# A change to a kernel

A Trainium2 kernel in raw Bass. Each change is traced through the code before it is run; then its result is given, and at the end why.

## The inputs

From the reference program:

~~~python
D_MODEL = 1024
BATCH = 1
SEQ = 256
DEPTH = 2
CHUNK = 64
N_MIXERS = 2
N_SSM_LAYERS = (DEPTH + N_MIXERS - 1) // N_MIXERS
N_ATTN_LAYERS = DEPTH // N_MIXERS
SSM_GROUP = 16
SSM_GROUPS = D_MODEL // SSM_GROUP
SSM_STATE = 64
DT_MIN = 1e-3
DT_MAX = 1e-1
DIFF_HEAD_DIM = 64
DIFF_HEADS = D_MODEL // (2 * DIFF_HEAD_DIM)
V_HEAD_DIM = 2 * DIFF_HEAD_DIM
ROPE_THETA = 10000.0
Q_BLOCK = 128
N_EXPERT_GROUPS = 4
EXPERTS_PER_GROUP = 8
TOP_K = 2
D_EXPERT = D_MODEL // 4
EPS = 1e-6
kernel_name = "hybrid_s5_diffattn_hiermoe_stream"
_drawn_inputs = setup_inputs
def setup_inputs(seed: int = 0) -> dict:
    key = jax.random.key(seed)
    ks = jax.random.split(key, 32)
    f32 = jnp.float32
    def nrm(k, shape, scale):
        return jax.random.normal(k, shape, f32) * scale
    NA, NB, L = N_SSM_LAYERS, N_ATTN_LAYERS, DEPTH
    G, P, HG = SSM_GROUPS, SSM_STATE, SSM_GROUP
    NG, NE, F = N_EXPERT_GROUPS, EXPERTS_PER_GROUP, D_EXPERT
    D = D_MODEL
    n_idx = jnp.arange(P, dtype=f32)
    return {
        'x': nrm(ks[0], (BATCH, SEQ, D), 1.0),
        'norm_mix_g': 1.0 + nrm(ks[1], (L, D), 0.02),
        'norm_ffn_g': 1.0 + nrm(ks[2], (L, D), 0.02),
        'final_norm_g': 1.0 + nrm(ks[3], (D,), 0.02),
        'ssm_w_in': nrm(ks[4], (NA, D, D), D ** -0.5),
        'ssm_lam_re': -0.5 + nrm(ks[5], (NA, G, P), 0.01),
        'ssm_lam_im': math.pi * n_idx + nrm(ks[6], (NA, G, P), 0.01),
        'ssm_log_dt': jax.random.uniform(ks[7], (NA, G), f32, math.log(DT_MIN), math.log(DT_MAX)),
        'ssm_b_re': nrm(ks[8], (NA, G, P, HG), (0.5 / HG) ** 0.5),
        'ssm_b_im': nrm(ks[9], (NA, G, P, HG), (0.5 / HG) ** 0.5),
        'ssm_c_re': nrm(ks[10], (NA, G, HG, P), (0.5 / P) ** 0.5),
        'ssm_c_im': nrm(ks[11], (NA, G, HG, P), (0.5 / P) ** 0.5),
        'ssm_d': nrm(ks[12], (NA, D), 1.0),
        'ssm_w_glu': nrm(ks[13], (NA, D, 2 * D), D ** -0.5),
        'attn_w_qkv': nrm(ks[14], (NB, D, 3 * D), D ** -0.5),
        'attn_lambda_q1': nrm(ks[15], (NB, DIFF_HEAD_DIM), 0.1),
        'attn_lambda_k1': nrm(ks[16], (NB, DIFF_HEAD_DIM), 0.1),
        'attn_lambda_q2': nrm(ks[17], (NB, DIFF_HEAD_DIM), 0.1),
        'attn_lambda_k2': nrm(ks[18], (NB, DIFF_HEAD_DIM), 0.1),
        'attn_subln_g': 1.0 + nrm(ks[19], (NB, V_HEAD_DIM), 0.02),
        'attn_w_o': nrm(ks[20], (NB, D, D), D ** -0.5),
        'moe_w_router_group': nrm(ks[21], (L, D, NG), D ** -0.5),
        'moe_b_router_group': nrm(ks[22], (L, NG), 0.01),
        'moe_w_router_expert': nrm(ks[23], (L, D, NG, NE), D ** -0.5),
        'moe_b_router_expert': nrm(ks[24], (L, NG, NE), 0.01),
        'moe_w_gate': nrm(ks[25], (L, NG, NE, D, F), D ** -0.5),
        'moe_w_up': nrm(ks[26], (L, NG, NE, D, F), D ** -0.5),
        'moe_w_down': nrm(ks[27], (L, NG, NE, F, D), F ** -0.5),
    }
def setup_inputs(seed=0):
    import zlib
    import numpy as np
    out = dict(_drawn_inputs(seed))
    spreads = {}
    factors = {'final_norm_g': 3.013, 'ssm_lam_re': 8.0, 'attn_subln_g': 3.108}
    for name, (base, spread) in spreads.items():
        noise = np.random.default_rng([zlib.crc32(name.encode()), seed]).standard_normal(out[name].shape)
        drawn = base * np.exp(spread * noise) if base else spread * noise
        out[name] = __import__('jax').numpy.asarray(drawn.astype(out[name].dtype))
    for name, factor in factors.items():
        out[name] = (out[name] * factor).astype(out[name].dtype)
    return out
~~~

## The kernel

This version passes the check below. Parts that the changes do not touch are left out, as marked.

~~~python
import math
from contextlib import ExitStack
import numpy as np
import concourse.bass as bass
from concourse import mybir
F32 = mybir.dt.float32
I32 = mybir.dt.int32
BF16 = mybir.dt.bfloat16
ALU = mybir.AluOpType
ACT = mybir.ActivationFunctionType
AX = mybir.AxisListType
P = 128
# ... lines 13 to 15 left out
KD = D // P
EPS = 1e-6
SB = 4
M = T // SB
PAIRS = 32
PC = 32
OCT = 8
SEG = 8
# ... lines 24 to 29 left out
NQ = E // QE
# ... lines 31 to 36 left out
LATE = 8
SPLIT = 9
# ... lines 39 to 42 left out
C_ID = 0
# ... lines 44 to 48 left out
C_ROPE = C_SKIP + PC
# ... lines 50 to 54 left out
def slot_plan():
    dense = range(6 * NQ, 6 * NQ + 16)
    order, used, plan = [(s, None) for s in TURNS] + [(SPLIT, None), (SPLIT1, None)], list(DENSE), []
    for i in range(2 * 6 * NQ + 8):
        at = next(n for n, (s, _) in enumerate(order) if not (s == LATE and i in dense) and not (s == SPLIT and i >= 6 * NQ) and not (s == SPLIT1 and i <= 6 * NQ + 16))
        if i == 6 * NQ + 16:
            at = next(n for n, (s, _) in enumerate(order) if s == LATE)
        if i == 6 * NQ + 17:
            at = next(n for n, (s, _) in enumerate(order) if s == SPLIT1)
# ... lines 64 to 89 left out
def spread(ap, axis, n):
    a = ap.unsqueeze(axis)
    shape = list(a.shape)
    shape[axis] = n
    return a.to_broadcast(shape)
def build(nc, a, out):
    with ExitStack() as ctx:
# ... lines 97 to 99 left out
        def sem(name):
            return ctx.enter_context(nc.semaphore(name))
# ... lines 102 to 110 left out
        small = sb("small", [P, 64])
        cum = [sb(f"cum{l}", [P, 17 + 9 * l], I32) for l in range(2)]
        work = sb("work", [P, 18560])
        ps = ctx.enter_context(nc.psum_tensor("ps", [P, 8, 512], F32))
        ident = con[:, C_ID:C_ID + P]
        before = con[:, C_BEFORE:C_ONES].bitcast(BF16)
        ones = con[:, C_ONES:C_MINUS].bitcast(BF16)
        minus = con[:, C_MINUS:C_SLOT].bitcast(BF16)
        def part(off, n):
            return work[:, off:off + n]
        Fw = part(0, 4096).rearrange("p (r c) -> p r c", r=PAIRS)
        W2 = part(4096, 8192).rearrange("p (i r c) -> p i r c", i=2, r=PAIRS)
        X = part(12288, 64 * M).rearrange("p (i l r h) -> p i l r h", i=2, l=SEG, r=PAIRS)
# ... lines 124 to 131 stand in the diff
        bb0 = part(o, 1024)
        o += 1024
# ... lines 134 to 138 left out
        U4 = gains[:].rearrange("p a n -> p (a n)").rearrange("p (r m) -> p r m", r=PAIRS)
        gT = part(0, 2048).rearrange("p (c t) -> p c t", c=KD)
        bb1 = xr[:, 1, :, :].rearrange("p k q -> p (k q)")
# ... lines 142 to 148 stand in the diff
        Bb = pre[:, 5120:6144].rearrange("p (i r c) -> p i r c", i=2, r=PAIRS)
        Cn = pre[:, 6144:7168].rearrange("p (i c s) -> p i c s", i=2, c=KD)
        Cc = pre[:, 7168:8192].rearrange("p (i r c) -> p i r c", i=2, r=PAIRS)
        Cb = pre[:, 8192:10240].rearrange("p (i r c) -> p i r c", i=2, r=PAIRS)
        Xs = [pre[:, 6144 + 1024 * n:7168 + 1024 * n].rearrange("p (i r m) -> p i r m", i=2, r=OCT) for n in range(PAIRS // OCT)]
        t1 = pre[:, 10240:10752]
# ... lines 155 to 167 stand in the diff
        GLU_AT = ((0, 3), (1, 2))
        GLU_OUT = (4, 6, 0, 2)
# ... lines 170 to 224 left out
        at = part(9216, 512)
# ... lines 226 to 236 left out
        s_d = sem("d_in")
        s_con, s_x, s_lam, s_bc, s_router, s_gain0, s_gains, s_gain, s_att = (
            sem(n) for n in ("con_in", "x_in", "lam_in", "bc_in", "router_in", "gain0_in", "gains_in", "gain_in", "att_in"))
        landed = [sem(f"landed{u}") for u in range(SLOTN)]
        out_done = sem("out_done")
        dstep, pstep = sem("dve_steps"), sem("pool_steps")
        squares, var_ready, root_ready, normed = (sem(n) for n in ("squares", "var_ready", "root_ready", "normed"))
        hT_psum, hT_ready, hT_late = sem("hT_psum"), sem("hT_ready"), sem("hT_late")
        g_psum, g_kept = sem("g_psum"), sem("g_kept")
        h_back, p0_ready, p1_ready, r1_done, r2_done = (sem(n) for n in ("h_back", "p0_ready", "p1_ready", "r1_done", "r2_done"))
        mixed = sem("mixed")
# ... lines 248 to 263 stand in the diff
        logits_done, gate_sub, gate_exp, mask_ready, pos_done, cum_ready = (
            sem(n) for n in ("logits_done", "gate_sub", "gate_exp", "mask_ready", "pos_done", "cum_ready"))
        sel_ready, scw_ready, gathered, xg_low, xg_high = (
            sem(n) for n in ("sel_ready", "scw_ready", "gathered", "xg_low", "xg_high"))
        gate_done, gu_done, sil_ready, hid_ready, turned = (
            sem(n) for n in ("gate_done", "gu_done", "sil_ready", "hid_ready", "turned"))
        down_done, y0_ready, y1_ready, scat0, scat1 = (
            sem(n) for n in ("down_done", "y0_ready", "y1_ready", "scat0", "scat1"))
        back_ready, x_new, x_free = sem("back_ready"), sem("x_new"), sem("x_free")
        w_kept, hi_ready, rest_ready, mid_ready, split_ready = (
            sem(n) for n in ("w_kept", "hi_ready", "rest_ready", "mid_ready", "split_ready"))
        x_late, rope_ready = sem("x_late"), sem("rope_ready")
        qkv_done, qkv_kept, v_kept, qk_turned, qkT_ready = (
            sem(n) for n in ("qkv_done", "qkv_kept", "v_kept", "qk_turned", "qkT_ready"))
        lam_sum, lam_exp = sem("lam_sum"), sem("lam_exp")
        scores_done, peak_ready, exp_ready, att_ready, att_turned, attT_ready, av_done = (
            sem(n) for n in ("scores_done", "peak_ready", "exp_ready", "att_ready", "att_turned", "attT_ready", "av_done"))
        osq, ovar, oroot, o_ready, o_turned, oT_ready, wo_done = (
            sem(n) for n in ("osq", "ovar", "oroot", "o_ready", "o_turned", "oT_ready", "wo_done"))
        final_ready = sem("final_ready")
# ... lines 284 to 306 left out
            return eng.value_load(cum[1][0:1, 17 + q:18 + q], min_val=0, max_val=MAXPASS * NQ)
        def qkv_bank(tt, c):
# ... lines 309 to 321 stand in the diff
            for i in range(2):
                copy(X[:, i, 0, pr, 1:SEG], src[:, i, SEG - 1, :, 0:SEG - 1])
                ins = copy(X[:, i, 1:SEG, pr, :], src[:, i, 0:SEG - 1, :, :])
# ... lines 325 to 327 left out
        def _(sp):
# ... lines 329 to 331 left out
            def columns(i, w, c0, kp):
                u = i if i < UNITS else slot_of(i)
                src = w.rearrange("(p k) n -> p k n" if kp else "(k p) n -> p k n", k=KD)
# ... lines 335 to 341 stand in the diff
                sp.dma_start(gq[:, i, :], g.rearrange("(k q) -> q k" if i == 2 else "(q k) -> q k", k=KD)).then_inc(s_gains, 16)
            def whole(l, q, j):
# ... lines 344 to 348 left out
                src = w[e0:e0 + 2, :].rearrange("e (p n) -> p e n", p=P)
                if slot_of(i) in (SPLIT, SPLIT1):
                    for e in range(2):
                        sp.dma_start(halves[slot_of(i)][e], src[:, e, :]).then_inc(here, 16)
                else:
                    sp.dma_start(places[slot_of(i)].rearrange("p (e n) -> p e n", e=2), src).then_inc(here, 16)
            def glu(half, c):
                u = GLU_AT[half][c]
                src = a["ssm_w_glu"][0].rearrange("(k p) n -> p k n", k=KD)
# ... lines 358 to 376 stand in the diff
                sp.dma_start(ffg[:, l, :], a["norm_ffn_g"][l].rearrange("(k q) -> q k", k=KD)).then_inc(s_router, 16)
                sp.dma_start(wr[:, l, :, 0:NG], a["moe_w_router_group"][l].rearrange("(k p) n -> p k n", k=KD)).then_inc(s_router, 16)
# ... lines 379 to 397 left out
            def freed(i):
# ... lines 399 to 412 left out
                at = last if last < 6 * NQ else last - 6 * NQ - 8
# ... lines 414 to 445 left out
        def _(pool):
# ... lines 447 to 449 left out
            def clear(v, pieces):
# ... lines 451 to 453 left out
                ins.then_inc(cleared, 1)
            clear(pre[:, 8192:10240], 2)
            clear(bb0, 1)
# ... lines 457 to 468 stand in the diff
                    pool.tensor_tensor(v4(t3), pw(0 if i == 0 else 2), cc(0), ALU.mult).then_inc(pstep, 1)
                    pool_link(pool.tensor_tensor(v4(t4), pw(1 if i == 0 else 0), cc(1), ALU.mult), 2 * n + 2)
                    pool.tensor_tensor(dense[:, n], v4(t3), v4(t4), ALU.subtract).then_inc(d_ready, 1)
                    pool.wait_ge(d_ready, n + 1)
# ... lines 473 to 475 left out
        @block.scalar
# ... lines 477 to 485 stand in the diff
                act.activation(xr[:, tt, :, :].rearrange("p k q -> p (k q)"), src, ACT.Square,
                               accum_out=small[:, 8 + tt:9 + tt]).then_inc(squares, 1)
            def keep_turned(i, banks):
                for b in range(2):
                    if i == 0:
                        act.wait_ge(hT_psum, b + 1)
                    for k in (2 * b, 2 * b + 1):
                        ins = act.activation(hT[:, k, :], ps[:, banks + b, 256 * (k % 2):256 * (k % 2) + 256], ACT.Copy,
                                             scale=gq[:, i, k:k + 1])
                    ins.then_inc(hT_ready, 1)
            def norm(first):
                act.activation(small[:, 40:41], con[:, C_TURN:C_TURN + 1], ACT.Sqrt)
                for tt, scat in enumerate((scat0, scat1)):
                    act.wait_ge(scat, first)
                    square(tt, total_S[tt])
                    root_tile(4, tt)
            def norm_raw(first):
                act.wait_ge(scat1, first)
                for tt in range(TT):
                    act.copy(x[:, tt, 512:1024], ps[:, 2 * tt + 1, :]).then_inc(x_late, 1)
# ... lines 506 to 517 left out
            def root_tile(i, tt):
                act.wait_ge(var_ready, VARS[i] + tt)
                act.activation(small[:, 12 + tt:13 + tt], small[:, 10 + tt:11 + tt], ACT.Sqrt).then_inc(root_ready, 1)
            def keep_tile(i, tt):
# ... lines 522 to 525 left out
                for k in range(4):
                    ins = act.activation(hT[:, k, tt * P:(tt + 1) * P], ps[:, TURN_AT[i][tt], P * k:P * k + P], ACT.Copy,
                                         scale=gain[:, k:k + 1])
                ins.then_inc(hT_ready, 1)
            act.wait_ge(warm, 1)
            act.activation(small[:, 40:41], small[:, 41:42], ACT.Sqrt)
            act.wait_ge(s_x, 32)
            for tt in range(TT):
# ... lines 534 to 540 stand in the diff
            act.wait_ge(g_psum, 1)
            act.copy(gq[:, 0, :], ps[:, 7, 0:KD]).then_inc(g_kept, 1)
# ... lines 543 to 545 left out
            act.activation(lam[:, 5, :], lam[:, 5, :], ACT.Sin).then_inc(sin_ready, 1)
            act.activation(lam[:, 6, :], lam[:, 6, :], ACT.Sin).then_inc(sin_ready, 1)
# ... lines 548 to 588 stand in the diff
                    act.wait_ge(v_done, 2 * o + b + 1)
                    inputs_kept(act.copy, o, b).then_inc(v_in, 1)
            def own(half, js=range(SB)):
                act.wait_ge(k_ready, half + 1)
                act.wait_ge(cleared, 4 + half)
                for j in js:
                    for r in range(4):
                        kps = ps[32 * r:32 * r + 32, 6 + half, :].rearrange("p (q n) -> p q n", q=KD // 2)
                        dst = Fw[32 * j:32 * j + 32, 16 * half:16 * half + 16, :].rearrange("p (q a) n -> p q a n", a=4)
                        act.copy(dst[:, :, r, 32 * (3 - j):P], kps[:, :, 0:32 * (j + 1)]).then_inc(f_ready, 1)
            def spread_w2(n):
                o, i = n // 2, n % 2
                if n == 0:
                    act.wait_ge(half_clear, 1)
                act.wait_ge(d_ready, n + 1)
                for g in range(2):
                    h = slice(64 * g, 64 * g + 64)
                    dst = W2[h, i, OCT * o:OCT * o + OCT, :].rearrange("p r (s c) -> p r s c", s=SB)[:, :, :, 16 * g:16 * g + 16]
# ... lines 607 to 647 stand in the diff
                    act.wait_ge(g_turned, o - 1)
                act.activation(act_y[:, o % 2, :, :].rearrange("p s (r c) -> p r s c", r=4),
                               ps[:, o, :].rearrange("p (r s c) -> p r s c", r=4, s=SB), ACT.Gelu_apprx_tanh).then_inc(gelu_ready, 1)
            def keep_g(o):
                act.wait_ge(g_turned, o + 1)
                for c in range(2):
                    ins = act.copy(gT[:, 2 * o + c, :].rearrange("p (h l s) -> p s l h", h=SEG, s=SB),
# ... lines 655 to 684 left out
            def moe(l):
# ... lines 686 to 704 left out
                def keep_gathered():
                    for k in range(4, KD):
                        ins = act.activation(xg[:, k, :], ps[:, 5, P * (k - 4):P * (k - 4) + P], ACT.Copy,
                                             scale=gq[:, 2 * l + 1, k:k + 1])
# ... lines 709 to 753 left out
            def keep_v(tt, cs):
                act.wait_ge(rope_ready, tt + 1)
                for c in cs:
                    act.wait_ge(qkv_done, 6 * tt + c + 1)
                    act.activation(vv[:, tt, 512 * c - 2048:512 * c - 1536], ps[:, qkv_bank(tt, c), :], ACT.Copy,
                                   scale=small[:, 14 + tt:15 + tt]).then_inc(v_kept, 1)
# ... lines 760 to 781 left out
            def keep_o(g):
                act.wait_ge(av_done, g + 1)
                if g < 2:
                    dst = osb[0][:, 512 * g:512 * g + 512]
                else:
                    dst = osb[1][:, 256 * (g - 2):256 * (g - 2) + 256]
# ... lines 788 to 792 left out
            def keep_oT(n):
                act.wait_ge(o_turned, n + 1)
                if n < 2:
                    dst, src = oT[:, 4 * n:4 * n + 4, 0:P], ps[:, 5 - n, :]
                else:
                    dst, src = oT[:, 2 * n - 4:2 * n - 2, P:2 * P], ps[:, 4, 0:2 * P]
# ... lines 799 to 845 left out
        def _(dve):
            count = [0]
            def link(ins):
                count[0] += 1
                ins.then_inc(dstep, 1)
                dve.wait_ge(dstep, count[0])
            TTo, TS, STT, RED = dve.tensor_tensor, dve.tensor_scalar, dve.scalar_tensor_tensor, dve.tensor_reduce
# ... lines 853 to 913 left out
            dve.sem_inc(arg_ready, 1)
# ... lines 915 to 929 left out
            link(TTo(V(5), V(5), V(6), ALU.subtract))
            link(TTo(V(3), V(4), V(0), ALU.mult))
# ... lines 932 to 943 stand in the diff
                TTo(s[0], v(0), w(0), ALU.mult)
# ... lines 945 to 947 left out
                TTo(dst(0), s[0], s[1], ALU.subtract)
                link(TTo(dst(1), s[2], s[3], ALU.add))
            def step_powers(lo, n, by, base):
# ... lines 951 to 959 left out
                TTo(mu[:, 0, lo:lo + n, :], s[0], s[1], ALU.subtract)
                link(TTo(mu[:, 1, lo:lo + n, :], s[2], s[3], ALU.add))
            def powers(table, lo, n, by, base):
                cmul(lambda i: table[:, i, lo:lo + n, :], n,
# ... lines 964 to 1009 stand in the diff
                cut = (lambda i: both[:, :, i, :]) if n is None else (lambda i: both[:, :, i, :, 0:n])
                link(TTo(dst, dst, cut(0), ALU.add))
                link(TTo(dst, dst, cut(1), ALU.add))
# ... lines 1013 to 1015 left out
                TTo(taps, taps, skip[:, 4 * half:4 * half + 4, :], ALU.add).then_inc(k_ready, 1)
# ... lines 1017 to 1026 stand in the diff
                for h in range(1, SEG - 1):
                    if half and h == 4:
                        skips(1)
                    advance(at(h + 1), at(h), mu4[:, :, :, 1, rs])
            def carried(o):
                pr = slice(OCT * o, OCT * o + OCT)
                flat = hT[:].rearrange("p k t -> p (k t)")
                n = 2 * OCT * SEG * (SEG - 1)
                tmp = [flat[:, n * k:n * k + n].rearrange("p (i l r h) -> p i l r h", i=2, l=SEG - 1, r=OCT) for k in range(2)]
                by = lambda i: spread(mu[:, i, 0:SEG - 1, pr], 3, SEG)
# ... lines 1037 to 1041 left out
                dst = X[:, :, 1:SEG, pr, :].rearrange("p i l r h -> p i l (r h)")
                if o == 1:
                    dve.wait_ge(d_ready, 8)
# ... lines 1045 to 1048 left out
                link(TTo(dst, dst, tmp[0].rearrange("p i l r h -> p i l (r h)"), ALU.add))
                for i in range(2):
                    ins = TTo(Xs[o][:, i, :, SEG:64].rearrange("p r (l h) -> p l r h", h=SEG), X[:, i, 1:SEG, pr, :], tmp[1][:, i], ALU.add)
                link(ins)
                dve.sem_inc(state, 1)
            for half in range(2):
                local_states(half)
# ... lines 1056 to 1061 stand in the diff
                carried(2 * half)
                carried(2 * half + 1)
# ... lines 1064 to 1258 left out
            def rotate(tt, c):
                cs = con[:, C_ROPE + 128 * tt:C_ROPE + 128 * tt + 64]
# ... lines 1261 to 1267 left out
                src = ps[:, c if tt == 0 else c % 2, :].rearrange("p (h n) -> p h n", h=8)
# ... lines 1269 to 1371 left out
        def _(pe):
# ... lines 1373 to 1412 left out
            pe.transpose(ps[:, 7, 0:KD], grow[0:KD, :], ident[0:KD, 0:KD]).then_inc(g_psum, 1)
            turn()
            def inputs(c, ks=range(KD)):
                if c % 4 == 0 and ks[0] == 0:
                    pe.wait_ge(landed[c // 4], 16)
                if c == 4 and ks[0] == 0:
                    pe.wait_ge(v_in, 1)
                if c == 6:
                    pe.wait_ge(v_in, 2)
                for k in ks:
                    if c == 0 and k % 2 == 0:
                        pe.wait_ge(hT_ready if k < 4 else hT_late, k // 2 % 2 + 1)
                    ins = mm(ps[:, c // 2, 256 * (c % 2):256 * (c % 2) + 256], win[c // 4][:, k, P * (c % 4):P * (c % 4) + P],
                             hT[:, k, :], start=(k == 0), stop=(k == KD - 1))
                if ks[-1] == KD - 1:
                    ins.then_inc(u_done, 1)
            def turn_params():
                pe.wait_ge(lam_ready, 1)
                pe.wait_ge(s_d, 16)
# ... lines 1432 to 1438 stand in the diff
                        for g in range(2):
                            ins = mm(ps[64 * g:64 * g + 64, 4 + i, 64 * q:64 * q + 64], Cn[:, i, q, :], idg[:, :, g, :],
                                     start=True, stop=True)
                ins.then_inc(c_psum, 1)
            def turn_w1(o, i):
                n = 2 * o + i
# ... lines 1445 to 1466 stand in the diff
                                 U4[:, OCT * o + r, :], start=True, stop=True)
                    if r % 4 == 3:
                        ins.then_inc(v_done, 1)
# ... lines 1470 to 1476 stand in the diff
                        for i in range(2):
                            for r in range(4):
                                pair = OCT * o + 4 * quad + r
                                at0 = P * (pair // 4 % 4)
                                ins = mm(ps[32 * r:32 * r + 32, 6 + pair // 16, at0 + lo:at0 + hi], BB[i][:, pair, :], tap[:, i, pair, 0:hi - lo],
                                         start=(i == 0), stop=(i == 1))
                ins.then_inc(k_done, 1)
            inputs(0)
            turn_params()
# ... lines 1486 to 1493 stand in the diff
            inputs(4, range(4))
            drive(1)
# ... lines 1496 to 1507 stand in the diff
            across = [4 * (n % 2) + n // 2 for n in range(OCT)]
            def rows(o, r):
                h = r // 4
                return ps[64 * h:64 * h + 64, o, P * (r % 4):P * (r % 4) + P]
            def y_taps(o):
                pe.wait_ge(f_ready, 16 if o < 2 else 32)
                pe.wait_ge(v_in, 6 if o < 2 else 8)
# ... lines 1515 to 1729 left out
            def values(g):
                b, h0, heads, _, _, obank, col = groups[g]
                pe.wait_ge(attT_ready, g + 1)
                pe.wait_ge(v_kept, 2 * b + 2)
                if g == 1:
                    pe.wait_ge(osq, 1)
                if g >= 2:
                    pe.wait_ge(osq, g)
                for h in range(heads):
                    for k in range(b + 1):
                        n = (b + 1) * h + k
                        ins = mm(ps[:, obank, col + P * h:col + P * h + P], atT[:, g % 2, P * n:P * n + P],
                                 vv[:, k, P * (h0 + h):P * (h0 + h) + P], start=(k == 0), stop=(k == b))
                ins.then_inc(av_done, 1)
            def turn_o(n):
                pe.wait_ge(o_ready, max(n, 1))
                src = osb[0][:, 512 * n:512 * n + 512] if n < 2 else osb[1][:, 256 * (n - 2):256 * (n - 2) + 256]
# ... lines 1747 to 1852 left out
~~~

## The check

Each version is built for the chip and then run in the instruction-level simulator with its race detector on. The run must end, and the outputs must be finite and agree with the reference within bounds. A version can fail by a data race, a semaphore race, a deadlock, NaN or inf, wrong values, a read of memory that it has not written, or a refusal by the build. The simulator fills memory that was never written with NaN and refuses most reads of bytes that still belong to an earlier tile.

## Change 1, to the kernel above

~~~diff
--- before.py
+++ after.py
@@ -124,8 +124,6 @@
         o = 12288 + 64 * M
         Pw = part(o, 3 * 5 * PAIRS).rearrange("p (i j r) -> p i j r", i=3, j=5)
         o += 480
-        sc2 = part(o, 64).rearrange("p (i r) -> p i r", i=2)
-        o += 64
         dcol = part(o, 8)
         o += 8
         act_y = xr[:, 0, :, :].rearrange("p (b s) n -> p b s n", b=2)
@@ -142,7 +140,9 @@
         BB = [v.rearrange("p (r c) -> p r c", r=PAIRS) for v in (bb0, bb1)]
         pre = ring[:, 3:6, :].rearrange("p u n -> p (u n)")
         first_of, second_of = pre[:, 0:4096], ring[:, 2, :]
-        W1 = [v[:, 0:2048].rearrange("p (i r j c) -> p i r j c", i=2, r=OCT, j=SB) for v in (first_of, second_of)]
+        W1 = [v.rearrange("p (i t j c) -> p i t j c", i=2, t=4, j=SB)
+              for v in (first_of[:, 0:1024], second_of[:, 0:1024], first_of[:, 0:1024], second_of[:, 1024:2048])]
+        Ps = first_of[:, 1024:1408].rearrange("p (i j r) -> p i j r", i=3, j=4)
         W1T = [v[:, 2048:4096].rearrange("p (i r c) -> p i r c", i=2, r=OCT) for v in (first_of, second_of)]
         Bn = pre[:, 4096:5120].rearrange("p (i r c) -> p i r c", i=2, r=PAIRS)
         mu = pre[:, 11264:12032].rearrange("p (i n r) -> p i n r", i=3, n=SEG)
@@ -155,13 +155,16 @@
         lam = pre[0:32, 11264:12288].rearrange("p (n c) -> p n c", c=P)
         lam2 = work[0:32, 12352:13376].rearrange("p (n c) -> p n c", c=P)
         scan4 = pre[:, 10240:11264]
-        mu4 = pre[:, 12032:12288].rearrange("p (n o i r) -> p o i n r", n=2, o=2, i=2)
+        scan_ps = ps[:, 7, :]
+        mu4_flat = pre[:, 12032:12288]
+        mu4 = mu4_flat.rearrange("p (n o i r) -> p o i n r", n=2, o=2, i=2)
         t3 = xr[:, 0, 0:4, :].rearrange("p k q -> p (k q)")
         t4 = xr[:, 0, 4:8, :].rearrange("p k q -> p (k q)")
         V_AT = (2, 0, 0, 2)
         dense = part(0, 4096).rearrange("p (n r s c) -> p n r s c", n=8, r=OCT, s=SB)
         mu_ps = ps[:, 6, 320:384].rearrange("p (i r) -> p i r", i=2)
-        powers_ps = ps[:, 6, 0:480].rearrange("p (i j r) -> p i j r", i=3, j=5)
+        powers_ps = ps[:, 6, 0:192].rearrange("p (i t j x) -> p i t j x", i=2, t=16, j=3)
+        mu4_ps = ps[:, 0, 0:64].rearrange("p (o i r) -> p o i r", o=2, i=2)
         second_ps = ps[:, 7, :]
         lam_ps = ps[:, 3, 0:128].rearrange("p (n r) -> p n r", n=4)
         sig = part(2048, 1024).rearrange("p (n c) -> p n c", n=2)
@@ -248,16 +251,18 @@
         dt_ready, er_ready, arg_ready, sin_ready = (sem(n) for n in ("dt_ready", "er_ready", "arg_ready", "sin_ready"))
         lam_ready, lam_psum, c_psum, c_ready = (sem(n) for n in ("lam_ready", "lam_psum", "c_psum", "c_ready"))
         cleared, half_clear, rest_clear, warm = sem("cleared"), sem("half_clear"), sem("rest_clear"), sem("warm")
-        u_done, u4_ready = sem("u_done"), sem("u4_ready")
+        u_done = sem("u_done")
         w1_ready, w1_first, w2_ready, w1_turned, w1T_ready = (
             sem(n) for n in ("w1_ready", "w1_first", "w2_ready", "w1_turned", "w1T_ready"))
         part_ready = sem("part_ready")
         k_done, k_ready, f_ready, v_done = (sem(n) for n in ("k_done", "k_ready", "f_ready", "v_done"))
         v_in = sem("v_in")
         bbar_ready, block_b, pow_ready = sem("bbar_ready"), sem("block_b"), sem("pow_ready")
+        swapped_ready, mu_first, mu_ready, mu4_ready, local_done = (
+            sem(n) for n in ("swapped_ready", "mu_first", "mu_ready", "mu4_ready", "local_done"))
         d_ready, u_staged = sem("d_ready"), sem("u_staged")
-        u_out = [None] + [sem(f"u_out{b}") for b in range(1, 4)]
-        u_in = [None] + [sem(f"u_in{b}") for b in range(1, 4)]
+        u_out = [sem(f"u_out{b}") for b in range(4)]
+        u_in = [sem(f"u_in{b}") for b in range(4)]
         state = sem("state")
         y_done, gelu_ready, g_turned, g_ready = (sem(n) for n in ("y_done", "gelu_ready", "g_turned", "g_ready"))
         glu_done, sig_ready, glu_prod = sem("glu_done"), sem("sig_ready"), sem("glu_prod")
@@ -309,13 +314,8 @@
             return c if tt == 0 else 6 if c == 5 else c % 2
         def first_item(eng, l):
             return 0 if l == 0 else eng.value_load(cum[0][0:1, 2 * NQ:2 * NQ + 1], min_val=1, max_val=MOST) + 1
-        def stack(copy, b, n):
-            quad, j = n // 4, n % 4
-            ups = ps[:, b, :].rearrange("p (c h l s) -> p c l h s", c=2, l=SEG, s=SB)
-            dst = U4[32 * j:32 * j + 32, :, :].rearrange("p (c a) (l h) -> p c a l h", a=4, l=SEG)[:, 2 * b:2 * b + 2, quad, :, :]
-            return copy(dst, ups[32 * quad:32 * quad + 32, :, :, :, SB - 1 - j])
-        passing = [nc.dram_tensor(f"passing{b}", (P, 512), F32).ap() for b in range(1, 4)]
-        staged = [None] + [pre[:, 4096 + 512 * (n % 2):4608 + 512 * (n % 2)] for n in range(3)]
+        passing = [nc.dram_tensor(f"passing{b}", (P, 512), F32).ap() for b in range(4)]
+        staged = [pre[:, 10752:11264], pre[:, 4096:4608], pre[:, 4608:5120], pre[:, 4096:4608]]
         def inputs_kept(copy, o, b):
             src = ps[:, V_AT[o] + b, :].rearrange("p (r i l h) -> p i l r h", r=4, i=2, l=SEG)
             pr = slice(OCT * o + 4 * b, OCT * o + 4 * b + 4)
@@ -335,7 +335,10 @@
                 sp.dma_start(win[u], src[:, :, c0:c0 + 512]).then_inc(landed[u], 16)
             columns(0, a["ssm_w_in"][0], 0, False)
             for i, n in enumerate(("re", "im")):
-                sp.dma_start(Bn[:, i, :, :], a["ssm_b_" + n][0].rearrange("(r g) p h -> (g p) r h", g=2)).then_inc(s_bc, 16)
+                for h in range(2):
+                    for g in range(2):
+                        sp.dma_start(Bn[64 * h:64 * h + 64, i, :, :].rearrange("p (t x) c -> p t x c", x=2)[:, :, g, :],
+                                     a["ssm_b_" + n][0].rearrange("(t h x) p c -> h x p t c", h=2, x=2)[h, g]).then_inc(s_bc, 16)
                 sp.dma_start(Cn[:, i, :, :], a["ssm_c_" + n][0].rearrange("(c g) h p -> (g h) c p", g=8)).then_inc(s_bc, 16)
             columns(1, a["ssm_w_in"][0], 512, False)
             for i, g in ((1, a["norm_ffn_g"][0]), (2, a["norm_mix_g"][1]), (3, a["norm_ffn_g"][1])):
@@ -358,19 +361,21 @@
                 c0 = 1024 * half + 512 * c
                 sp.dma_start(win[u], src[:, :, c0:c0 + 512]).then_inc(landed[u], 16)
             def restack(b):
-                sp.wait_ge(u_staged, 2 * b)
-                sp.dma_start(passing[b - 1], staged[b]).then_inc(u_out[b], 16)
+                sp.wait_ge(u_staged, 2 * b + 2)
+                sp.dma_start(passing[b], staged[b]).then_inc(u_out[b], 16)
                 sp.wait_ge(u_out[b], 16)
-                rows = passing[b - 1].rearrange("(q c) (k s m) -> c k q s m", q=4, k=2, s=SB)
+                rows = passing[b].rearrange("(q c) (k s m) -> c k q s m", q=4, k=2, s=SB)
                 for j in range(SB):
                     dst = U4[32 * j:32 * j + 32, OCT * b:OCT * b + OCT, :].rearrange("c (k q) m -> c k q m", k=2)
                     sp.dma_start(dst, rows[:, :, :, SB - 1 - j, :]).then_inc(u_in[b], 16)
+            restack(0)
             restack(1)
             glu(0, 0)
             restack(2)
             restack(3)
             glu(1, 0)
             sp.wait_ge(v_done, 8)
+            sp.wait_ge(d_ready, 8)
             glu(0, 1)
             glu(1, 1)
             for l in range(2):
@@ -457,12 +462,12 @@
             pool.wait_ge(hT_psum, 1)
             clear(bb1, 1)
             pool.wait_ge(rest_clear, 1)
-            pool.wait_ge(pow_ready, 1)
+            pool.wait_ge(swapped_ready, 5)
             pool.wait_ge(c_ready, 2)
             v4 = lambda v: v.rearrange("p (r j c) -> p r j c", r=OCT, j=SB)
             for o in range(PAIRS // OCT):
                 pr = slice(OCT * o, OCT * o + OCT)
-                pw = lambda i: spread(Pw[:, i, 1:5, pr].rearrange("p j r -> p r j"), 3, 16)
+                pw = lambda i: spread(Ps[:, i, :, pr].rearrange("p j r -> p r j"), 3, 16)
                 cc = lambda i: spread(Cc[:, i, pr, :], 2, SB)
                 for i in range(2):
                     n = 2 * o + i
@@ -477,9 +482,12 @@
         def _(act):
             def dma(dst, src, s):
                 act.dma_start(dst, src).then_inc(s, 16)
-            dma(lam[:, 0, :], a["ssm_lam_re"][0].rearrange("(r g) p -> r (g p)", g=2), s_lam)
-            dma(lam[:, 1, :], a["ssm_lam_im"][0].rearrange("(r g) p -> r (g p)", g=2), s_lam)
-            dma(small[0:32, 0:2], a["ssm_log_dt"][0].rearrange("(r g) -> r g", g=2), s_lam)
+            for g in range(2):
+                at = slice(16 * g, 16 * g + 16)
+                for i, n in enumerate(("re", "im")):
+                    dma(lam[at, i, :].rearrange("t (h p) -> t h p", h=2),
+                        a["ssm_lam_" + n][0].rearrange("(t h x) p -> x t h p", h=2, x=2)[g], s_lam)
+                dma(small[at, 0:2], a["ssm_log_dt"][0].rearrange("(t h x) -> x t h", h=2, x=2)[g], s_lam)
             dma(grow[0:8, :], a["norm_mix_g"][0].rearrange("(k q) -> k q", k=KD), s_gain0)
             dma(drep[0:8, :], a["ssm_d"][0].rearrange("(c p) -> c p", p=P), s_d)
             def square(tt, src):
@@ -534,7 +542,7 @@
                 square(tt, x[:, tt, :])
             act.wait_ge(var_ready, 1)
             act.activation(small[:, 12:14], small[:, 10:12], ACT.Sqrt).then_inc(root_ready, 1)
-            act.wait_ge(s_lam, 48)
+            act.wait_ge(s_lam, 96)
             act.activation(small[0:32, 2:4], small[0:32, 0:2], ACT.Exp).then_inc(dt_ready, 1)
             act.wait_ge(er_ready, 1)
             act.activation(lam[:, 4, :], lam[:, 2, :], ACT.Exp).then_inc(sin_ready, 1)
@@ -548,41 +556,66 @@
             for n in range(4):
                 ins = act.activation(part(8192 + 1024 * n, 1024), con[:, 0:1024], ACT.Copy, scale=0.0)
             ins.then_inc(rest_clear, 1)
+            def keep_u(b, cs=range(2)):
+                if b == 3:
+                    act.wait_ge(u_out[1], 16)
+                for c in cs:
+                    act.wait_ge(u_done, 2 * b + c + 1)
+                    src = ps[:, b, 256 * c:256 * c + 256].rearrange("p (h l s) -> p s l h", l=SEG, s=SB)
+                    act.copy(staged[b][:, 256 * c:256 * c + 256].rearrange("p (s l h) -> p s l h", s=SB, l=SEG), src).then_inc(u_staged, 1)
+            def signed_c():
+                act.wait_ge(cleared, 1)
+                for i in range(2):
+                    for g in range(2):
+                        h = slice(64 * g, 64 * g + 64)
+                        act.activation(Cb[h, i, :, 16 * g:16 * g + 16], Cc[h, i, :, :],
+                                       ACT.Copy, scale=(-1.0 if i else 1.0)).then_inc(c_ready, 1)
+            def blocks_b():
+                act.wait_ge(cleared, 3)
+                for i in range(2):
+                    for g in range(2):
+                        for h in range(2):
+                            dst = BB[i][64 * g:64 * g + 64, :, 16 * g:16 * g + 16].rearrange("p (t h) c -> p t h c", h=2)
+                            src = Bb[64 * h:64 * h + 64, i, :, :].rearrange("p (t x) c -> p t x c", x=2)
+                            act.copy(dst[:, :, h, :], src[:, :, g, :]).then_inc(block_b, 1)
+            def swap_powers():
+                act.wait_ge(pow_ready, 1)
+                for g in range(2):
+                    for h in range(2):
+                        dst = Ps[64 * g:64 * g + 64, 0:2, :, :].rearrange("p i j (t h) -> p i j t h", h=2)
+                        src = Pw[64 * h:64 * h + 64, 0:2, 1:5, :].rearrange("p i j (t x) -> p i j t x", x=2)
+                        act.copy(dst[:, :, :, :, h], src[:, :, :, :, g]).then_inc(swapped_ready, 1)
+                act.wait_ge(swapped_ready, 4)
+                act.activation(Ps[:, 2, :, :], Ps[:, 1, :, :], ACT.Copy, scale=-1.0).then_inc(swapped_ready, 1)
+                act.copy(mu[:, 0:2, 0, :], Ps[:, 0:2, 3, :]).then_inc(mu_first, 1)
+            def multipliers(to, values):
+                act.copy(to[:, 0:4:3], spread(values(0), 1, 2))
+                act.copy(to[:, 1], values(1))
+                act.activation(to[:, 2], values(1), ACT.Copy, scale=-1.0).then_inc(mu4_ready, 1)
+            def keep_mu4():
+                flat = mu4_flat.rearrange("p (n q r) -> p q n r", n=2, q=4)
+                multipliers(flat, lambda i: mu[:, i, 0:SEG:SEG - 1, :])
+                act.activation(mu[:, 2, :, :], mu[:, 1, :, :], ACT.Copy, scale=-1.0).then_inc(mu4_ready, 1)
+            keep_u(0, (0,))
             act.wait_ge(c_psum, 1)
             for i in range(2):
                 act.copy(Cc[:, i, :, :].rearrange("p r c -> p (r c)"), ps[:, 4 + i, :]).then_inc(c_ready, 1)
-            act.wait_ge(cleared, 1)
-            for i in range(2):
-                for g in range(2):
-                    h = slice(64 * g, 64 * g + 64)
-                    act.activation(Cb[h, i, :, 16 * g:16 * g + 16], ps[h, 4 + i, :].rearrange("p (r c) -> p r c", r=PAIRS),
-                                   ACT.Copy, scale=(-1.0 if i else 1.0)).then_inc(c_ready, 1)
-            def stack_by(b, ns):
-                act.wait_ge(u_done, 2 * b + 2)
-                for n in ns:
-                    stack(act.copy, b, n).then_inc(u4_ready, 1)
-            def keep_u(b):
-                act.wait_ge(u_done, 2 * b + 2)
-                if b == 3:
-                    act.wait_ge(u_out[1], 16)
-                for c in range(2):
-                    src = ps[:, b, 256 * c:256 * c + 256].rearrange("p (h l s) -> p s l h", l=SEG, s=SB)
-                    act.copy(staged[b][:, 256 * c:256 * c + 256].rearrange("p (s l h) -> p s l h", s=SB, l=SEG), src).then_inc(u_staged, 1)
+            swap_powers()
+            keep_u(0, (1,))
             def first(o):
-                if o >= 2:
-                    act.wait_ge(w1_turned, 2 * o - 2)
+                if o == 2:
+                    act.wait_ge(w1_turned, 2)
                 if o == 0:
                     act.wait_ge(bbar_ready, 1)
                 for i in range(2):
-                    act.copy(W1[o % 2][:, i, :, 0, :].rearrange("p r (g c) -> p r g c", g=2),
-                             spread(Bb[:, i, OCT * o:OCT * o + OCT, :], 2, 2)).then_inc(w1_first, 1)
+                    act.copy(W1[o][:, i, :, 0, :], Bb[:, i, OCT * o:OCT * o + OCT, :].rearrange("p (t x) c -> p t (x c)", x=2)).then_inc(w1_first, 1)
             def keep_w1T(o, i):
                 act.wait_ge(w1_turned, 2 * o + i + 1)
                 if o >= 2:
                     act.wait_ge(v_done, 2 * o - 2)
-                src = ps[:, 4:6, :].rearrange("p b (r g c) -> p (b r) g c", g=2, c=64)
+                src = ps[:, 4 + i, :].rearrange("p (r c) -> p r c", c=64)
                 for g in range(2):
-                    act.activation(W1T[o % 2][:, i, :, 64 * g:64 * g + 64], src[:, :, g, :], ACT.Copy,
+                    act.activation(W1T[o % 2][:, i, :, 64 * g:64 * g + 64], src, ACT.Copy,
                                    scale=con[:, C_HALF + g:C_HALF + g + 1]).then_inc(w1T_ready, 1)
             def keep_x(o, bs):
                 for b in bs:
@@ -607,41 +640,40 @@
                     ins = act.copy(dst, dense[h, n])
                 if i:
                     ins.then_inc(w2_ready, 1)
-            stack_by(0, range(6))
             first(0)
             first(1)
-            stack_by(0, range(6, 16))
             keep_w1T(0, 0)
+            spread_w2(0)
+            keep_w1T(0, 1)
             keep_u(1)
-            keep_w1T(0, 1)
             keep_w1T(1, 0)
-            spread_w2(0)
             first(2)
-            spread_w2(1)
+            first(3)
             keep_x(0, (0, 1))
             keep_w1T(1, 1)
+            spread_w2(1)
+            keep_x(1, (0,))
+            act.wait_ge(mu_ready, 1)
+            multipliers(ps[:, 0, 0:64].rearrange("p (q r) -> p q r", q=4), lambda i: mu[:, i, 0, 0:16])
+            keep_x(1, (1,))
+            keep_mu4()
             spread_w2(2)
-            first(3)
-            keep_x(1, (0, 1))
+            signed_c()
+            blocks_b()
             spread_w2(3)
-            act.wait_ge(cleared, 3)
-            for i in range(2):
-                for g in range(2):
-                    h = slice(64 * g, 64 * g + 64)
-                    act.copy(BB[i][h, :, 16 * g:16 * g + 16], Bb[h, i, :, :]).then_inc(block_b, 1)
             keep_u(2)
             keep_w1T(2, 0)
+            keep_w1T(2, 1)
+            own(0, (0, 1))
+            keep_u(3)
+            keep_w1T(3, 0)
+            keep_w1T(3, 1)
+            own(0, (2,))
+            keep_x(2, (0, 1))
+            own(0, (3,))
+            keep_x(3, (0, 1))
             spread_w2(4)
-            keep_w1T(2, 1)
             spread_w2(5)
-            keep_w1T(3, 0)
-            own(0, (0,))
-            keep_u(3)
-            keep_w1T(3, 1)
-            own(0, (1,))
-            keep_x(2, (0, 1))
-            own(0, (2, 3))
-            keep_x(3, (0, 1))
             def gelu(o):
                 act.wait_ge(y_done, o + 1)
                 if o >= 2:
@@ -932,12 +964,9 @@
             link(TTo(V(4), V(5), V(0), ALU.mult))
             dve.sem_inc(lam_ready, 1)
             dve.wait_ge(lam_psum, 5)
-            dve.memset(Pw[:, 0, 0, :], 1.0)
-            dve.memset(Pw[:, 1:3, 0, :], 0.0)
             dve.memset(X[:, :, 0, :, 0:1], 0.0)
-            dve.tensor_copy(Pw[:, 0, 1, :], lam_ps[:, 0, :])
-            dve.tensor_copy(Pw[:, 1, 1, :], lam_ps[:, 1, :])
-            dve.tensor_copy(sc2[:], lam_ps[:, 2:4, :])
+            for i in range(2):
+                dve.tensor_copy(Pw[:, i, 1, :].rearrange("p (t x) -> p x t", x=2), lam_ps[:, i, :].rearrange("p (x t) -> p x t", x=2))
             link(dve.tensor_copy(dcol, ps[:, 3, 192:200]))
             def cmul(dst, n, v, w):
                 s = [t1[:, 128 * k:128 * k + 32 * n].rearrange("p (n r) -> p n r", n=n) for k in range(4)]
@@ -964,46 +993,43 @@
                      lambda i: table[:, i, base:base + n, :], lambda i: spread(table[:, i, by, :], 1, n))
             powers(Pw, 2, 1, 1, 1)
             powers(Pw, 3, 2, 2, 1)
-            link(TS(Pw[:, 2, 1:5, :], Pw[:, 1, 1:5, :], -1.0, None, ALU.mult))
             dve.sem_inc(pow_ready, 1)
-            link(dve.tensor_copy(powers_ps[:, 0:2, :, :], Pw[:, 0:2, :, :]))
-            dve.wait_ge(s_bc, 64)
-            r16 = lambda v: v.rearrange("p (r c) -> p r c", r=PAIRS)
             for i in range(2):
-                TTo(r16(t1), Bn[:, i, :, :], spread(lam_ps[:, 2, :], 2, 16), ALU.mult)
-                link(TTo(r16(second_ps), Bn[:, 1 - i, :, :], spread(lam_ps[:, 3, :], 2, 16), ALU.mult))
-                link(TTo(Bb[:, i, :, :], r16(t1), r16(second_ps), ALU.add if i else ALU.subtract))
+                ins = dve.tensor_copy(powers_ps[:, i].rearrange("p t j x -> p j t x"), Pw[:, i, 1:4, :].rearrange("p j (t x) -> p j t x", x=2))
+            link(ins)
+            dve.wait_ge(s_bc, 160)
+            r16 = lambda v: v.rearrange("p (t x c) -> p t x c", t=16, x=2)
+            scale_of = lambda i: spread(lam_ps[:, 2 + i, :].rearrange("p (x t) -> p t x", x=2), 3, 16)
+            of = lambda v: v.rearrange("p (t x) c -> p t x c", x=2)
+            for i in range(2):
+                TTo(r16(t1), of(Bn[:, i, :, :]), scale_of(0), ALU.mult)
+                link(TTo(r16(second_ps), of(Bn[:, 1 - i, :, :]), scale_of(1), ALU.mult))
+                link(TTo(of(Bb[:, i, :, :]), r16(t1), r16(second_ps), ALU.add if i else ALU.subtract))
             dve.sem_inc(bbar_ready, 1)
-            v3 = lambda v: v[:, 0:OCT * 48].rearrange("p (r j c) -> p r j c", r=OCT, j=3)
+            v5 = lambda v: v[:, 0:OCT * 48].rearrange("p (t j x c) -> p t j x c", t=4, j=3, x=2)
             def weights(o):
-                pr = slice(OCT * o, OCT * o + OCT)
-                pw = lambda i: spread(powers_ps[:, i, 1:4, pr].rearrange("p j r -> p r j"), 3, 16)
-                bb = lambda i: spread(Bb[:, i, pr, :], 2, 3)
-                if o >= 2:
-                    dve.wait_ge(w1_turned, 2 * o - 2)
+                pw = lambda i: spread(powers_ps[:, i, 4 * o:4 * o + 4], 4, 16)
+                bb = lambda i: spread(of(Bb[:, i, OCT * o:OCT * o + OCT, :]), 2, 3)
+                if o == 2:
+                    dve.wait_ge(w1_turned, 2)
                 for i in range(2):
-                    TTo(v3(t1), pw(0), bb(i), ALU.mult)
-                    link(TTo(v3(second_ps), pw(1), bb(1 - i), ALU.mult))
-                    link(TTo(W1[o % 2][:, i, :, 1:4, :].rearrange("p r j (g c) -> p r j g c", g=2), spread(v3(t1), 3, 2),
-                             spread(v3(second_ps), 3, 2), ALU.add if i else ALU.subtract))
+                    TTo(v5(t1), pw(0), bb(i), ALU.mult)
+                    link(TTo(v5(second_ps), pw(1), bb(1 - i), ALU.mult))
+                    link(TTo(W1[o][:, i, :, 1:4, :].rearrange("p t j (x c) -> p t j x c", x=2), v5(t1), v5(second_ps),
+                             ALU.add if i else ALU.subtract))
                     dve.sem_inc(w1_ready, 1)
             weights(0)
             weights(1)
-            link(dve.tensor_copy(mu[:, 0:2, 0, :], Pw[:, 0:2, 4, :]))
+            dve.wait_ge(mu_first, 1)
             step_powers(1, 1, 0, 0)
             step_powers(2, 2, 1, 0)
             step_powers(4, 4, 3, 0)
-            link(TS(mu[:, 2, :, :], mu[:, 1, :, :], -1.0, None, ALU.mult))
+            dve.sem_inc(mu_ready, 1)
             weights(2)
             weights(3)
-            ends = lambda i: mu[:, i, 0:SEG:SEG - 1, :]
-            dve.tensor_copy(mu4[:, 0, 0], ends(0))
-            dve.tensor_copy(mu4[:, 1, 0], ends(1))
-            dve.tensor_copy(mu4[:, 0, 1], ends(2))
-            link(dve.tensor_copy(mu4[:, 1, 1], ends(0)))
-            def advance(dst, src, by, n=None):
+            def advance(dst, src, by, n=None, table=scan4):
                 o = src.shape[2:]
-                both = scan4[:, 0:4 * math.prod(o)]
+                both = table[:, 0:4 * math.prod(o)]
                 form = "p (o i r) -> p o i r" if n is None else "p (o i r h) -> p o i r h"
                 both = both.rearrange(form, o=2, i=2, r=16)
                 link(TTo(both, spread(src, 1, 2), by if n is None else spread(by, 4, SEG), ALU.mult))
@@ -1017,10 +1043,16 @@
             def local_states(half):
                 rs = slice(16 * half, 16 * half + 16)
                 dve.wait_ge(v_in, 8 if half else 4)
+                dve.wait_ge(mu4_ready, 3 if half else 1)
                 for l in range(1, SEG):
                     n = SEG if l < SEG - 1 else SEG - 1
                     dst = X[:, :, l + 1, rs, :] if l < SEG - 1 else X[:, :, 0, rs, 1:SEG]
-                    advance(dst, X[:, :, l, rs, :], mu4[:, :, :, 0, rs], n)
+                    if half == 0:
+                        advance(dst, X[:, :, l, rs, :], mu4_ps, n, scan_ps)
+                    else:
+                        advance(dst, X[:, :, l, rs, :], mu4[:, :, :, 0, rs], n)
+                if half == 0:
+                    dve.sem_inc(local_done, 1)
             def carries(half):
                 rs = slice(16 * half, 16 * half + 16)
                 at = lambda h: X[:, :, 0, rs, h]
@@ -1056,6 +1088,7 @@
                 if half == 0:
                     link(TTo(skip, spread(con[:, C_SKIP:C_SKIP + PC], 1, KD), spread(dcol, 2, PC), ALU.mult))
                     skips(0)
+                    dve.wait_ge(mu4_ready, 3)
                 carries(half)
                 if half == 0:
                     dve.wait_ge(u_done, 8)
@@ -1432,7 +1465,7 @@
                 for n in range(4):
                     pe.transpose(lam_ps[:, n, :], lam2[:, n + 1, :], ident[0:32, 0:32]).then_inc(lam_psum, 1)
                 pe.transpose(ps[:, 3, 192:200], drep[0:8, :], ident[0:8, 0:8]).then_inc(lam_psum, 1)
-                pe.wait_ge(s_bc, 64)
+                pe.wait_ge(s_bc, 160)
                 idg = ident.rearrange("p (r g h) -> p r g h", g=2, h=16)
                 for i in range(2):
                     for q in range(KD):
@@ -1445,22 +1478,20 @@
                 pe.wait_ge(w1_ready, n + 1)
                 pe.wait_ge(w1_first, n + 1)
                 if n == 0:
-                    pe.wait_ge(c_ready, 6)
-                else:
-                    pe.wait_ge(w1T_ready, 2 * n)
-                for r in range(OCT):
-                    ins = pe.transpose(ps[:, 4 + r // 4, P * (r % 4):P * (r % 4) + P],
-                                       W1[o % 2][:, i, r, :, :].rearrange("p j c -> p (j c)"), ident)
+                    pe.wait_ge(c_ready, 2)
+                if o:
+                    pe.wait_ge(w1T_ready, 4 * o - 2 + 2 * i)
+                for t in range(4):
+                    ins = pe.transpose(ps[:, 4 + i, P * t:P * t + P], W1[o][:, i, t, :, :].rearrange("p j c -> p (j c)"), ident)
                 ins.then_inc(w1_turned, 1)
             def drive(o):
                 pe.wait_ge(w1T_ready, 4 * o + 4)
-                if o == 0:
-                    pe.wait_ge(u4_ready, 16)
-                    pe.wait_ge(bbar_ready, 1)
-                else:
-                    pe.wait_ge(u_in[o], 16 * SB)
+                pe.wait_ge(u_in[o], 16 * SB)
+                if o == 1:
+                    pe.wait_ge(u_staged, 4)
                 if o == 2:
                     pe.wait_ge(v_in, 4)
+                    pe.wait_ge(local_done, 1)
                 for r in range(OCT):
                     for i in range(2):
                         ins = mm(ps[:, V_AT[o] + r // 4, P * (r % 4) + 64 * i:P * (r % 4) + 64 * i + 64], W1T[o % 2][:, i, r, :],
@@ -1470,7 +1501,8 @@
             def taps(o):
                 pe.wait_ge(w2_ready, o + 1)
                 if o == 0:
-                    pe.wait_ge(block_b, 4)
+                    pe.wait_ge(block_b, 8)
+                    pe.wait_ge(c_ready, 6)
                     pe.wait_ge(w1_ready, 8)
                 for quad in range(2):
                     for lo, hi, tap in ((0, PC, Cb), (PC, P, W2)):
@@ -1486,8 +1518,9 @@
             inputs(1)
             inputs(2)
             turn_w1(0, 0)
-            inputs(3)
+            inputs(3, range(4))
             turn_w1(0, 1)
+            inputs(3, range(4, KD))
             turn_w1(1, 0)
             drive(0)
             turn_w1(1, 1)
@@ -1496,12 +1529,12 @@
             inputs(4, range(4, KD))
             inputs(5)
             turn_w1(2, 0)
+            turn_w1(2, 1)
             inputs(6)
-            turn_w1(2, 1)
             taps(0)
             taps(1)
+            inputs(7)
             turn_w1(3, 0)
-            inputs(7)
             turn_w1(3, 1)
             drive(2)
             drive(3)
~~~

### Trace

**Step 1. Hunks in order.**
- Layout: `sc2` goes. `W1` becomes four 1024-column buffers, with W1[0] and W1[2] shared. `Ps` is placed at first_of 1024:1408.
- PSUM: `scan_ps` (bank 7), `powers_ps` as 192 columns of bank 6, and `mu4_ps` (bank 0, 0:64); in SBUF, `mu4_flat`.
- Semaphores: `u4_ready` goes; `swapped_ready`, `mu_first`, `mu_ready`, `mu4_ready`, `local_done`, `u_out[0]` and `u_in[0]` arrive.
- `stack` goes; block 0 passes through DRAM and `staged[0]` = pre 10752:11264.
- SP: `Bn` loads are split by h and g, `restack(0)` is added, and a `d_ready` 8 wait is added.
- Pool reads `Ps` after `swapped_ready` 5.
- ACT: `lam` loads reordered, split `keep_u`, `signed_c`, `blocks_b`, `swap_powers`, `multipliers`, `keep_mu4`, and a new order.
- DVE: new layouts in `weights`, and `local_states(0)` through PSUM.
- PE: four transposes per `turn_w1`, with new waits and order.

**Step 2. Load counts.** ACT issues 2 × 3 = 6 loads on `s_lam`, giving 96, and waits 96. For `s_bc`, `Bn` gives 2·4·16 = 128 and `Cn` gives 32, so 160; both printed waits are 160. DVE's waits on lines 853 to 913 are left out.

**Step 3. Index algebra.** A lam row is 16x+t and its column is 64h+p, for group 4t+2h+x. After the transpose, the partition is 64h+p and the column 16x+t. `Pw` stores it as 2t+x. `swap_powers` writes partition 64g+p, column 2t+h, from column 2t+g. Pair 2t+h with half g is group 4t+2h+g, as needed. `blocks_b` uses the same mapping and makes 8 increments, matching `block_b` 8.

**Step 4. W1 lifetimes.** W1[2] overwrites W1[0]. `first(2)` and `weights(2)` both wait `w1_turned` 2, after both turns of o=0. W1[3] has its own columns 1024:2048, below W1T at 2048. A transposed bank holds 4·128 columns, read as r=2t+h by 64, matching `W1T[:, i, r, ...]`. `turn_w1(1,0)` waits `w1T_ready` 2, `turn_w1(1,1)` waits 4, and `turn_w1(3,1)` waits 12. Each bank is read before it is rewritten.

**Step 5. Ps.** Four copies raise `swapped_ready` to 4, ACT waits for it, and the negation makes 5. Pool then reads i = 0, 1, 2 with j = 0..3. `glu(0,1)` overwrites ring slot 3, which holds `Ps`. Does Pool still read it? The line `sp.wait_ge(d_ready, 8)` closes that.

**Step 6. Staging.** `staged[0]` overlaps `scan4` at 10752:11264. The first `scan4` use comes after `v_in` 4, which needs `drive(0)`, `u_in[0]` 64 and, before that, `u_out[0]` 16. `staged[1]` overlays `Bn`; `first(0)` waited `bbar_ready`. `drive(1)` overwrites banks 0 and 1, and `u_staged` 4 covers their copies. `drive(0)` lost its `bbar_ready` wait, but `w1T_ready` 4 implies `w1_ready` 2, which DVE raises after the last read of `lam_ps` in bank 3.

**Step 7. Split keep_u.** `keep_u(0, (0,))` waits only `u_done` 1 and reads bank 0 columns 0:256. PE may then be running `inputs(1)`, which writes bank 0 columns 256:512. No printed wait orders the two. The bytes are disjoint, but the Trainium skill's PSUM page says a TensorE write and a ScalarE read in one bank and quadrant collide even at disjoint columns. `keep_u(1)` has the same shape against `inputs(3, range(4, KD))`. This is a possible race report, depending on whether bank overlap without byte overlap is flagged.

**Step 8. Progress.** `mu_first` comes from ACT before `first(0)`, so DVE's power steps proceed to `mu_ready`. ACT writes `mu4_ps` after `keep_x(1, (0,))` empties bank 0, and `mu4_ready` becomes 1. After `keep_mu4` it is 3. DVE's waits of 1 and 3 are met. `own(0, (0, 1))` needs `k_ready`, hence taps 0 and 1, hence `w2_ready` 2 from `spread_w2(3)` and `c_ready` 6 from `signed_c`, both earlier on ACT. `drive(2)` waits `local_done` before rewriting bank 0. No cycle appears in the printed lines.

**Step 9. PSUM scan operands.** The largest product is 2·2·16·8 = 512 floats, which is bank 7 exactly. The multiply reads `X` from SBUF and `mu4_ps` from PSUM; each add reads one PSUM tensor. Each thus takes one PSUM tensor input. Taps 0 and 1 write bank 6 only, so bank 7 is free.

**Step 10. Contents of the multiplier table.** `advance` forms `by[o, i] * src[i]` through `spread(src, 1, 2)`, then adds `cut(0)` and `cut(1)` over i into `dst[o]`. A complex product needs by[0,0]=re, by[0,1]=-im, by[1,0]=+im and by[1,1]=re. The removed lines did this: `mu4[:, 1, 0]` took `ends(1)` and `mu4[:, 0, 1]` took `ends(2)`, the negated part.

**Step 11. Does the new table agree?** Both views flatten (o i) into q = 2o+i. `to[:, 0:4:3]` fills q=0 and q=3 with re, correct. `to[:, 1]` is o=0, i=1 and receives `values(1)` = +im. `to[:, 2]` is o=1, i=0 and receives the value scaled by -1. Could the consumer have swapped axes? `mu4` still reads `"p (n o i r) -> p o i n r"`, `mu4_ps` reads `"p (o i r) -> p o i r"`, and `advance` keeps its axis order. Could the source be negated? `mu[:, 0:2, 0, :]` copies `Ps[:, 0:2, 3, :]`, the plain power, and only index 2 is negated. Nothing compensates.

**Step 12. Effect.** With s = (sr, si), the update becomes (re·sr + im·si, -im·sr + re·si), a multiply by the conjugate. It reaches every step of `local_states` in both halves and every `carries` step, since n=1 is filled the same way. `carried`, `W1` and the own-block taps keep the true sign. Imaginary rates run to about 63π, so phases are large and the states differ plainly while staying finite.

**Step 13. Ranking.** The conjugated table is certain on every schedule. The bank overlap of Step 7 would be met earlier if bank-level overlap is reported, but it touches disjoint bytes and is less certain. The forecast is a run that ends with finite, wrong outputs.

Verdict before the run: it gives wrong values (chance of passing: 4 in 100).

### Result

The version failed with a data race.

~~~text
PsumBankConflict: PSUM bank conflict (core 0): PE WRITE(ps) and the earlier Activation READ(ps) both use PSUM bank 0, partitions 0-31, and nothing orders them: the earlier instruction is Activation instruction #26 and engine PE is only synchronized with Activation instructions through #21.
Prior Instruction I-636 : ACT TensorCopy wait:S[u_done]>=1 out=[dt.float32@ring_set+23040:[[24576, 128], [1, 256]]] in=[dt.float32@ps_set:[[4096, 128], [1, 4], [4, 8], [32, 8]]]  update:S[u_staged]++1
Current Instruction I-5976 :  PE Matmult out=[dt.float32@ps_set+256:[[4096, 128], [1, 256]]] in=[dt.float32@hT_set:[[2048, 128], [1, 256]], dt.float32@ring_set+128:[[24576, 128], [1, 128]]] start_tensor_calc=True stop_tensor_calc=False tile_size=(128, 128) tile_position=(0, 0) 
~~~

## Trying a fix

Step 7: I-636 is `keep_u(0, (0,))` at `u_done` 1, I-5976 the first matmul of `inputs(1)`, both bank 0. Waiting `2 * b + 2` orders all four banks and keeps the split. Step 11's swapped signs in `multipliers` are mended too.

~~~diff
--- before.py
+++ after.py
@@ -561,5 +561,5 @@
                     act.wait_ge(u_out[1], 16)
                 for c in cs:
-                    act.wait_ge(u_done, 2 * b + c + 1)
+                    act.wait_ge(u_done, 2 * b + 2)
                     src = ps[:, b, 256 * c:256 * c + 256].rearrange("p (h l s) -> p s l h", l=SEG, s=SB)
                     act.copy(staged[b][:, 256 * c:256 * c + 256].rearrange("p (s l h) -> p s l h", s=SB, l=SEG), src).then_inc(u_staged, 1)
@@ -591,6 +591,6 @@
             def multipliers(to, values):
                 act.copy(to[:, 0:4:3], spread(values(0), 1, 2))
-                act.copy(to[:, 1], values(1))
-                act.activation(to[:, 2], values(1), ACT.Copy, scale=-1.0).then_inc(mu4_ready, 1)
+                act.copy(to[:, 2], values(1))
+                act.activation(to[:, 1], values(1), ACT.Copy, scale=-1.0).then_inc(mu4_ready, 1)
             def keep_mu4():
                 flat = mu4_flat.rearrange("p (n q r) -> p q n r", n=2, q=4)
~~~

Each staging copy now follows both column groups of its bank, so no PE write is open there. `inputs(1)` needs nothing that ACT does after `keep_u(0, (0,))`, and the later `keep_u` calls already needed the same final count, so no deadlock is added. The table again holds -im at q=1 and +im at q=2, with unchanged `mu4_ready` counts. The remaining risk is a further ordering fault the first stop hid, or one in left-out lines. Chance of passing: 77 in 100.

The patched version failed with a data race.

~~~text
RaceCondition: Single-core race (core 0)
WRITE(ps) without proper synchronization with prior op READ(ps) which is Activation instruction #66, but this WRITE is only synchronized with Activation instructions through #63.
Prior Instruction I-694 : ACT TensorCopy wait:S[v_done]>=3 out=[dt.float32@work_set+12353:[[18560, 128], [8, 4], [1, 7]]] in=[dt.float32@ps_set+56:[[4096, 128], [128, 4], [1, 7]]] 
Current Instruction I-699 : ACT TensorCopy wait:S[mu_ready]>=1 out=[dt.float32@ps_set:[[4096, 128], [48, 2], [1, 16]]] in=[dt.float32@ring_set+23552:[[24576, 128], [0, 2], [1, 16]]] 
~~~

### A second try, on top of the first

The run shows the bank conflict gone and another fault, which it hid, now visible. I-694, Activation #66, is a copy of `keep_x(1, (0,))`: it waits `v_done` 3 and reads `ps` from column 56. I-699 is the first write of `multipliers` into `ps[:, 0, 0:64]`; its output starts at column 0 with steps 48 and 1, so it covers 48:64 and meets those reads. Its wait, `mu_ready` 1, comes from DVE and leaves ACT synchronized with its own work only through #63; issue order on ACT does not order the pair. A repair must make ACT wait for its own copy. `v_in` counts 1 and 2 for `keep_x(0, (0, 1))` and 3 for this one, so `v_in` 3 names it. Other rewrites, such as `first(2)`, `first(3)` and `keep_mu4`, have their order through `w1_turned`, fresh columns and `mu_ready`.

~~~diff
--- before.py
+++ after.py
@@ -655,4 +655,5 @@
             keep_x(1, (0,))
             act.wait_ge(mu_ready, 1)
+            act.wait_ge(v_in, 3)
             multipliers(ps[:, 0, 0:64].rearrange("p (q r) -> p q r", q=4), lambda i: mu[:, i, 0, 0:16])
             keep_x(1, (1,))
~~~

The wait counts an increment that ACT has already issued, so it cannot deadlock, and the fourth increment of `v_in` is issued after it, so it is safe. It orders all reads of bank 0 by `keep_x(1, (0,))` before the multiplier writes. The corrected signs stay. The risk left is one more ordering fault later in the rearranged section, where this stop has shown nothing, or a mismatch with a left-out line. Chance of passing: 72 in 100.

The patched version passed the check.

The run confirms that the patched version passes; it was not run on a chip. Both waits cure their races by real ordering. `keep_u(0, (0,))` stays in place but gives up its overlap with `inputs(1)`. The exchanged rows of `multipliers` were not tested alone. "A repair must make ACT wait" is too strong: order reaching ACT through another engine serves too.

## Why change 1 failed

The rule that decides the first race comes from the message and the Trainium skill's PSUM page: two engines' accesses to one bank and quadrant need ordering, whatever the columns. Before the change, `stack_by` and `keep_u` both waited for `2 * b + 2`, so both halves of a bank were written before Activation read either.

The second race follows another rule, borne out by its message: an engine's write over bytes that the same engine read earlier needs proof that the read has completed. Before the change the multipliers lived in SBUF and DVE wrote them, so Activation wrote nothing over bank 0 there.

A chip could be harmed by the first. The page reports that a TensorE write meeting a ScalarE read in one bank and quadrant raises `PSUM_COLLISION` and mostly spoils the read, disjoint columns included. Whether these two would overlap in time on a chip was not run.

The trace in hindsight. Step 7 found the exact pair and the rule, then called it only "a possible race report", and step 13 ranked it below the table because it "touches disjoint bytes". That discount had no support. The page says to guard PSUM by bank × quadrant, not by address, and reports collisions at disjoint columns. With no wait between the copy and `inputs(1)`, the fault needed no particular timing to be reported, and it comes well before `local_states`.

Step 7 also stopped at `keep_u(1)`. `keep_u(2)` against `inputs(5)` and `keep_u(3)` against `inputs(7)` had the same per-half wait.

Step 8 took `keep_x(1, (0,))` as having emptied bank 0 before the same engine's `multipliers` wrote there. Issue order is not completion. The second run stopped on just that pair, and the patched version passes with `act.wait_ge(v_in, 3)` between them.

The conjugated table of steps 10 to 12 was a genuine further fault by the algebra. The patched version exchanges `to[:, 1]` and `to[:, 2]`. No run carried the conjugated table as far as a comparison of values, so its effect was not seen.

To carry over. When a change splits the evacuation of a PSUM bank into halves with a wait per half, check that the other half's matmuls are ordered against the first copy, by bank and quadrant. Disjoint columns do not lower the certainty of the fault. When an engine then writes over bytes it has just read, look for a wait, direct or through another engine, or an explicit drain, that proves its own reads complete.
